# A change to a kernel

A Trainium2 kernel in raw Bass. Each change is traced through the code before it is run; then its result is given, and at the end why.

## The inputs

From the reference program:

~~~python
D_MODEL = 1024
BATCH = 1
SEQ = 1024
DEPTH = 1
DEC_BATCH = 8
DEC_SEQ = 4
PAST_LEN = 2048
PAGE_SIZE = 128
NORM_EPS = 1e-6
GDN_HEADS = 8
GDN_DK = 128
GDN_DV = 128
GDN_CONV = 4
GDN_CHUNK = 64
GDN_QK_WIDTH = GDN_HEADS * GDN_DK
GDN_WIDTH = GDN_HEADS * GDN_DV
GDN_CONV_DIM = 2 * GDN_QK_WIDTH + GDN_WIDTH
SWA_Q_HEADS = 16
SWA_KV_HEADS = 4
SWA_HEAD_DIM = 64
SWA_GROUP = SWA_Q_HEADS // SWA_KV_HEADS
SWA_WIDTH = SWA_Q_HEADS * SWA_HEAD_DIM
SWA_KV_WIDTH = SWA_KV_HEADS * SWA_HEAD_DIM
WINDOW = 128
IN_SIZES = (GDN_QK_WIDTH, GDN_QK_WIDTH, GDN_WIDTH, GDN_WIDTH, GDN_HEADS, GDN_HEADS, SWA_WIDTH, SWA_KV_WIDTH, SWA_KV_WIDTH, D_MODEL, D_MODEL)
IN_DIM = sum(IN_SIZES)
N_GROUPS = 4
EXPERTS_PER_GROUP = 8
N_EXPERTS = N_GROUPS * EXPERTS_PER_GROUP
TOP_K = 2
EXPERT_FF = 512
MOE_BLOCK = 128
kernel_name = 'hybrid_gdn_swa_sink_hmoe_step'
~~~

The reference program's inputs, by name, type and shape:

~~~text
x_prompt: float32 [1, 1024, 1024]
x_sample: float32 [8, 4, 1024]
state_gdn: float32 [1, 8, 8, 128, 128]
state_conv: float32 [1, 8, 3, 3072]
cache_k_win: float32 [1, 8, 128, 4, 64]
cache_v_win: float32 [1, 8, 128, 4, 64]
c_prompt: float32 [1, 1024]
c_sample: float32 [8, 1024]
w_ada: float32 [1, 1024, 6144]
b_ada: float32 [1, 6144]
g_mix_pre: float32 [1, 1024]
g_mix_post: float32 [1, 1024]
g_ffn_pre: float32 [1, 1024]
g_ffn_post: float32 [1, 1024]
w_in: float32 [1, 1024, 7696]
conv_w: float32 [1, 4, 3072]
a_log: float32 [1, 8]
dt_bias: float32 [1, 8]
gdn_norm: float32 [1, 128]
sinks: float32 [1, 16]
w_br_gdn: float32 [1, 1024, 1024]
w_br_swa: float32 [1, 1024, 1024]
w_out: float32 [1, 1024, 1024]
w_group: float32 [1, 1024, 4]
b_group: float32 [1, 4]
w_router: float32 [1, 1024, 32]
b_router: float32 [1, 32]
w_gate: float32 [1, 32, 1024, 512]
w_up: float32 [1, 32, 1024, 512]
w_down: float32 [1, 32, 512, 1024]
~~~

## The kernel

This version passes the check below. Parts that the changes do not touch are left out, as marked.

~~~python
from contextlib import ExitStack
import concourse.bass as bass
from concourse import mybir
ACT = mybir.ActivationFunctionType
ALU = mybir.AluOpType
AX_X = mybir.AxisListType.X
F32 = mybir.dt.float32
F32R = mybir.dt.float32r
I32 = mybir.dt.int32
U32 = mybir.dt.uint32
P = 128
D = 1024
KD = D // P
T = 1024
NB, TS = 8, 4
NS = NB * TS
NT = T // P
TA = T + NS
H, DK = 8, 128
CONV = 4
QH, KVH, DH = 16, 4, 64
GQ = QH // KVH
WIN = 128
NG, EG = 4, 8
NE = NG * EG
FF = 512
# ... lines 27 to 29 left out
CA = 4096
CQB = CA + 2 * H
# ... lines 32 to 39 left out
def kmajor(w):
    return w.rearrange("(k p) n -> p k n", p=P)
# ... lines 42 to 45 left out
class Kit:
    def __init__(self, nc, ctx):
        self.nc, self.ctx = nc, ctx
    def sb(self, name, shape, dt=F32):
        return self.ctx.enter_context(self.nc.sbuf_tensor(name, shape, dt))
    def sb_reused(self, name, shape):
        at = -(-self.nc.sbuf_base // 32) * 32
        raw = self.sb(name, shape)
        return raw, self.nc.alloc_sbuf_tensor_at(name + "_r", shape, F32R, offset=at)
    def psum(self, name, shape=(P, 512)):
        return self.ctx.enter_context(self.nc.psum_tensor(name, list(shape), F32))
    def sem(self, name):
        return self.ctx.enter_context(self.nc.semaphore(name))
# ... lines 59 to 100 left out
def front(nc, c, x_prompt, x_sample, c_prompt, c_sample, w_ada, b_ada, g_pre, w_in, a_log, dt_bias, conv_w, state_conv):
    R = 1 + NB
# ... lines 103 to 112 left out
    with ExitStack() as ctx:
# ... lines 114 to 117 left out
        brow, two = k.sb("ada_bias", [1, 6 * D]), k.sb("ada_two", [1, R])
# ... lines 119 to 130 left out
        B = [k.psum(f"fr_b{n}") for n in range(8)]
# ... lines 132 to 137 left out
        mul, modded, m_turned, m_ready = k.sem("mod_mul"), k.sem("mod_rows_out"), k.sem("mod_turned"), k.sem("mod_T_ready")
# ... lines 139 to 141 left out
        ab_mul, ab_copied, ab_turned, cleared = k.sem("ab_mul"), k.sem("ab_copied"), k.sem("ab_turned"), k.sem("ab_cleared")
        va, vb, vv, vp = k.sem("ab_act"), k.sem("ab_act2"), k.sem("ab_dve"), k.sem("ab_pe")
        src = kmajor(w_ada[0])
        xT = lambda n: B[4 + n // 2][:, (n % 2) * TG:(n % 2 + 1) * TG]
        with nc.Block() as block:
            @block.sync
            def _(sp):
                def load(n):
                    g, kk = divmod(n, KD)
                    sp.dma_start(w[n % RING][:], src[:, kk, g * GC:(g + 1) * GC]).then_inc(w_loaded[n % RING], 16)
# ... lines 152 to 372 left out
def delta_prompt(nc, c, w_in, gdn_norm, out_state):
# ... lines 374 to 380 left out
    with ExitStack() as ctx:
# ... lines 382 to 384 left out
        hh, hl = k.sb("gd_hh", [P, KD, TA], F32R), c.hT_r
# ... lines 386 to 393 left out
        S = k.sb("gd_S", [P, P])
        vn = k.sb("gd_vn", [P, P])
        grp = lambda n: [k.sb(f"gd_{n}{g}", [P, C4]) for g in range(2)]
        E, DT, qd, qkm, AT, Y, YT, T1, k2, kdt, vt = (grp(n) for n in (
            "E", "DT", "qd", "qkm", "AT", "Y", "YT", "T1", "k2", "kdt", "vt"))
        nwT = k2
        am = [[k.sb(f"gd_am{g}{b}", [P, C4]) for b in range(2)] for g in range(2)]
        kt = E
# ... lines 402 to 406 left out
        pv = k.psum("gd_pv")
        sem = k.sem
# ... lines 409 to 412 left out
        halo, staged, qk_taps, qk_proj, qk_evac, v_proj, v_evac, z_proj, z_evac = (sem("gd_" + n) for n in (
# ... lines 414 to 421 left out
        at_out, blocks_in, eyes, cleared, zeros_out, solving, solved, y_out = (sem("gd_" + n) for n in (
            "at_out", "blocks_in", "eyes", "cleared", "zeros_out", "solving", "solved", "y_out"))
        wt, nw, s_zero, vps, vns, sps, ss, o_sq, o_sum, o_log, o_root, o_gate, o_done, stored = (sem("gd_" + n) for n in (
# ... lines 425 to 443 left out
        with nc.Block() as block:
# ... lines 445 to 451 left out
            def _(sp):
                def load(t, j):
                    sp.dma_start(w[t][:], wsrc[:, :, bass.ds(j * P + (CQ, CK, CV, CZ)[t], P)]).then_inc(w_loaded[t], 16)
# ... lines 455 to 526 left out
            def _(act):
# ... lines 528 to 565 left out
                def body(i, nxt):
# ... lines 567 to 600 left out
                    for l in (4, 5, 6):
                        for g in range(2):
# ... lines 603 to 605 left out
                            else:
                                nc.scalar.activation(v4(T1[g][HP:P, :])[:, :, 0:HP], v4(X[g][0][HP:P, :])[:, :, 0:HP], ACT.Copy).then_inc(t1, 1)
                        if l == 4:
                            for g in range(2):
                                act.wait_ge(vturned, i * 2 + g + 1)
                                nc.scalar.activation(vt[g][:], pp[g][:], ACT.Copy, scale=0.5).then_inc(vts, 1)
# ... lines 612 to 615 left out
                    for g in range(2):
                        act.wait_ge(wt, i * 2 + g + 1)
                        nc.scalar.activation(nwT[g][:], pp[g][:], ACT.Copy, scale=-1.0).then_inc(nw, 1)
# ... lines 619 to 624 left out
                    for g in range(2):
                        act.wait_ge(sps, i * 8 + 4 * g + 4)
# ... lines 627 to 638 left out
                for n in range(KD):
                    nc.scalar.activation(hh[:, n, :], c.hT[:, n, :], ACT.Copy).then_inc(h_high, 1)
# ... lines 641 to 657 left out
            def _(dve):
                def conv(t, j, k0, k1):
                    out, n = (qk_conv, j * 8 + t * 4) if t < 2 else (v_conv, j * 4)
                    if k0 == 0:
# ... lines 662 to 664 left out
                        else:
                            dve.wait_ge(staged, j * 2 + 2)
                            dve.wait_ge(v_evac, j * 3 + 3)
                        nc.vector.tensor_scalar(y[t][:], pre[:, t, 0:T], tw[:, t, 0:1], None, ALU.mult).then_inc(out, 1)
                    for a in range(max(k0, 1), k1):
                        dve.wait_ge(out, n + a)
                        nc.vector.scalar_tensor_tensor(y[t][:], pre[:, t, a:a + T], tw[:, t, a:a + 1], y[t][:], ALU.mult, ALU.add).then_inc(out, 1)
# ... lines 672 to 679 left out
                def solve(i):
                    def step(ins, n):
                        ins.then_inc(solving, 1)
# ... lines 683 to 693 left out
                def body(i, nxt):
                    dve.wait_ge(stored, i * 16)
                    nc.vector.memset(S[:], 0.0).then_inc(s_zero, 1)
                    dve.wait_ge(z_tanh, i + 1)
                    nc.vector.scalar_tensor_tensor(z[:], th[2][:], 1.0, zraw[:], ALU.add, ALU.mult).then_inc(z_silu, 1)
                    dve.wait_ge(staged, i * 2 + 2)
# ... lines 700 to 712 left out
                    for g in range(2):
                        nc.vector.tensor_tensor(qd[g][:], y[0][:, g * C4:(g + 1) * C4], T1[g][:], ALU.mult).then_inc(qds, 1)
# ... lines 715 to 719 left out
                        nc.vector.tensor_tensor(qkm[g][:], X[g][1][:], DT[g][:], ALU.mult).then_inc(qds, 1)
# ... lines 721 to 731 left out
                    for l in (4, 5):
# ... lines 733 to 735 left out
                        for g in range(2):
                            dve.wait_ge(yturned, i * 4 + (l - 4) * 2 + g + 1)
                            nc.vector.tensor_copy(YT[g][:], X[g][1][:]).then_inc(yts, 1)
# ... lines 739 to 743 left out
                    for g in range(2):
# ... lines 745 to 747 left out
                        nc.vector.tensor_tensor(corner(YT[g]), corner(YT[g]), corner(X[g][1]), ALU.subtract).then_inc(yts, 1)
                    for ch in range(NT):
                        dve.wait_ge(vps, i * 8 + ch + 1)
                        nc.vector.tensor_scalar(vn[:], pv[:, 0:P], col(BETA, ch), None, ALU.mult).then_inc(vns, 1)
                        dve.wait_ge(sps, i * 8 + ch + 1)
                        nc.vector.scalar_tensor_tensor(S[:], S[:], col(GE, ch), pps[:, 0:P], ALU.mult, ALU.add).then_inc(ss, 1)
# ... lines 754 to 762 left out
                    for g in range(2):
# ... lines 764 to 768 left out
                        nc.vector.scalar_tensor_tensor(qd[g][:], E[g][:], 0.5, DT[g][:], ALU.mult, ALU.mult).then_inc(o_done, 1)
                low(0, 0)
                for n in range(KD):
                    dve.wait_ge(h_high, n + 1)
                    nc.vector.tensor_tensor(hl[:, n, :], c.hT[:, n, :], hh[:, n, :].bitcast(F32), ALU.subtract).then_inc(h_low, 1)
# ... lines 774 to 785 left out
            def _(pe):
# ... lines 787 to 831 left out
                def body(i, nxt):
                    pe.wait_ge(z_evac, i * 3 + 3)
                    pe.wait_ge(staged, i * 2 + 1)
# ... lines 835 to 872 left out
                    for l in (4, 5, 6):
# ... lines 874 to 898 left out
                        for g in range(2):
# ... lines 900 to 902 left out
                            if l < 6:
                                quad(X[g][0], YT[g], T1[g]).then_inc(p2, 1)
# ... lines 905 to 911 left out
                    for g in range(2):
# ... lines 913 to 915 left out
                        quad(pp[g], k2[g], YT[g]).then_inc(wt, 1)
# ... lines 917 to 921 left out
                    for ch in range(NT):
# ... lines 923 to 928 left out
                        nc.tensor.matmul(pv[:, 0:P], nwT[g][:, at], S[:], start=False, stop=True).then_inc(vps, 1)
                        nc.tensor.matmul(X[g][0][:, at], S[:], qd[g][:, at], start=True, stop=False)
                        if nxt:
                            z_unit(3 * ch, i + 1)
                        pe.wait_ge(vns, i * 8 + ch + 1)
                        nc.tensor.matmul(X[g][0][:, at], vn[:], qkm[g][:, at], start=False, stop=True)
                        nc.tensor.matmul(pps[:, 0:P], kdt[g][:, at], vn[:], start=True, stop=True).then_inc(sps, 1)
# ... lines 936 to 942 left out
                for n in range(KD):
                    pe.wait_ge(h_low, n + 1)
                    for u in range(3):
                        for v, (a, b) in enumerate(passes(0, n, slice(u * C3, (u + 1) * C3))):
                            last = nc.tensor.matmul((pps, pv, pp[0])[u][:, 0:C3], a, b, start=(n == 0 and v == 0), stop=(n == KD - 1 and v == 2))
# ... lines 948 to 954 left out
def conv_outputs(nc, c, w_in, out_p, out_s):
    NTL = 3 * H
    R = NB * (CONV - 1)
    with ExitStack() as ctx:
# ... lines 959 to 963 left out
        ps = [k.psum(f"co_s{n}") for n in range(6)]
        pp = k.psum("co_p")
        oa_loaded = k.sem("co_oa_loaded")
        packed, turned, out, stored = k.sem("co_packed"), k.sem("co_turned"), k.sem("co_out"), k.sem("co_stored")
        with nc.Block() as block:
# ... lines 969 to 987 left out
            def _(sp):
                sp.dma_start(c.wkv[:], kmajor(w_in[0])[:, :, CKB:CKB + 2 * KVH * DH]).then_inc(c.kv_loaded, 16)
                sp.dma_start(c.oaT[:, :, 0:T], c.oa_s.rearrange("h p t -> p h t")).then_inc(oa_loaded, 16)
# ... lines 991 to 994 left out
                sp.wait_ge(oa_loaded, 16)
def delta_sample(nc, c, gdn_norm, state_gdn, out_state):
    HS = H * NS
    with ExitStack() as ctx:
        k = Kit(nc, ctx)
        y = k.sb("ds_y", [P, 3 * H, NB, TS])
        tmp = k.sb("ds_tmp", [P, 3 * H, NB, TS])
        sq = k.sb("ds_sq", [P, 2 * HS])
        gn = k.sb("ds_gn", [P, 1])
        zt = k.sb("ds_zt", [P, HS])
        EG = k.sb("ds_EG", [P, HS])
        qd = k.sb("ds_qd", [P, HS])
        nwT = k.sb("ds_nwT", [P, HS])
# ... lines 1008 to 1046 stand in the diff
                def step(ins):
                    n[0] += 1
                    ins.then_inc(pools, 1)
                    pool.wait_ge(pools, n[0])
                step(nc.gpsimd.memset(bm[:], 1.0))
                step(nc.gpsimd.affine_select(out=bm[:], in_=bm[:], compare_op=ALU.is_ge, fill=0.0, base=0, pattern=[[-TS, NB], [1, NS]], channel_multiplier=0))
                step(nc.gpsimd.affine_select(out=bm[:], in_=bm[:], compare_op=ALU.is_ge, fill=0.0, base=TS - 1, pattern=[[TS, NB], [-1, NS]], channel_multiplier=0))
                step(nc.gpsimd.memset(cm[:], 1.0))
# ... lines 1055 to 1083 stand in the diff
                act.wait_ge(act_s, 4)
                nc.scalar.activation(sq[:], sq[:], ACT.Exp, scale=-0.5).then_inc(act_s, 1)
                act.wait_ge(pes, 2)
# ... lines 1087 to 1092 stand in the diff
                nc.scalar.activation(nwT[:], B[0][:, 0:HS], ACT.Copy, scale=-1.0).then_inc(act_s, 1)
                act.wait_ge(sps, 2 * H)
                nc.scalar.activation(osq[:], pO[:, 0:HS], ACT.Square).then_inc(act_s, 1)
                act.wait_ge(pes, 9)
                nc.scalar.activation(r[:], B[7][:, 0:HS], ACT.Ln, scale=1.0 / DK, bias=c.bias[:, 0:1]).then_inc(act_s, 1)
                act.wait_ge(act_s, 11)
                nc.scalar.activation(r[:], r[:], ACT.Exp, scale=-0.5).then_inc(act_s, 1)
            @block.vector
            def _(dve):
                n = [0]
                def step(ins):
                    n[0] += 1
                    ins.then_inc(vec, 1)
                    dve.wait_ge(vec, n[0])
                taps = c.taps[:].rearrange("p s h j -> p (s h) j")
                tap = lambda j: taps[:, :, j:j + 1].unsqueeze(3).to_broadcast([P, 3 * H, NB, TS])
# ... lines 1109 to 1121 left out
                step(nc.vector.tensor_tensor(qd[:], yf[:, 0:HS], EG[:], ALU.mult))
# ... lines 1123 to 1126 left out
                step(nc.vector.tensor_tensor(h3(AT[:]), h3(AT[:]), par(c.beta).to_broadcast([NS, H, NS]), ALU.mult))
                step(nc.vector.tensor_tensor(qkm[:], B[3][0:NS, 0:HS], DT[:], ALU.mult))
                step(nc.vector.tensor_tensor(h3(a0[:]), h3(AT[:]), m8(c.levels[:, 0]), ALU.mult))
                step(nc.vector.tensor_tensor(h3(a1[:]), h3(AT[:]), m8(c.levels[:, 1]), ALU.mult))
                step(nc.vector.tensor_tensor(h3(YT[:]), m8(c.ident[:]), h3(a0[:]), ALU.subtract))
                dve.wait_ge(kvT, 1)
                for m in range(2):
                    at = slice(m * 512, (m + 1) * 512)
                    step(nc.vector.tensor_copy(kt[:, at], B[4 + m][0:NS, :]))
                    step(nc.vector.tensor_scalar(vt[:, at], B[6 + m][0:NS, :], 0.5, None, ALU.mult))
                step(nc.vector.tensor_tensor(h3(k2[:]), h3(kt[:]), par(c.eg).to_broadcast([NS, H, P]), ALU.mult))
                step(nc.vector.tensor_tensor(h3(kdt[:]), h3(kt[:]), par(c.kd).to_broadcast([NS, H, P]), ALU.mult))
                dve.wait_ge(pes, 5)
# ... lines 1140 to 1157 stand in the diff
                dve.wait_ge(act_s, 12)
                step(nc.vector.scalar_tensor_tensor(c.oaT[:, :, T:TA], h3(o1[:]), 0.5, h3(r[:]), ALU.mult, ALU.mult))
            @block.tensor
            def _(pe):
                def heads(f):
                    for h in range(H):
                        last = f(h, slice(h * NS, (h + 1) * NS))
                    last.then_inc(pes, 1)
# ... lines 1166 to 1185 stand in the diff
                        last = nc.tensor.transpose(B[4 + 2 * s + h // 4][0:NS, (h % 4) * P:(h % 4 + 1) * P], yf[:, at:at + NS], c.ident[:])
# ... lines 1187 to 1217 stand in the diff
    KV = KVH * DH
    with ExitStack() as ctx:
# ... lines 1220 to 1235 stand in the diff
                    at = slice(s * TS, (s + 1) * TS)
                    sp.dma_start(outs[8][0, s, WIN - TS:WIN].rearrange("w h d -> w (h d)"), c.ks[at, 0:KV]).then_inc(stored, 16)
                    sp.dma_start(outs[9][0, s, WIN - TS:WIN].rearrange("w h d -> w (h d)"), c.ks[at, KV:2 * KV]).then_inc(stored, 16)
                sp.wait_ge(stored, 16 * (2 + 2 * NB))
                sp.wait_ge(old, 32)
            @block.gpsimd
            def _(pool):
# ... lines 1243 to 1272 stand in the diff
    SCALE = DH ** -0.5
    with ExitStack() as ctx:
        k = Kit(nc, ctx)
        wq = [k.sb(f"wp_wq{u}", [P, KD, GQ * DH]) for u in range(2)]
        wk = [k.sb(f"wp_wk{u}", [P, KD, 2 * DH]) for u in range(2)]
        qT = k.sb("wp_qT", [P, 2, T])
        kT = k.sb("wp_kT", [P, WIN + T])
        vh = k.sb("wp_vh", [P, NT + 1, DH])
        mask = k.sb("wp_mask", [P, 2, W2])
        nsink = k.sb("wp_nsink", [P, QH])
        nsh = k.sb("wp_nsh", [P, GQ])
        s = [k.sb(f"wp_s{b}", [P, GQ, W2]) for b in range(2)]
        pt = [[k.sb(f"wp_pt{b}{m}", [P, C4]) for m in range(2)] for b in range(2)]
        mx, nm, es, sm, den, rd = ([k.sb(f"wp_{n}{b}", [P, GQ]) for b in range(2)] for n in ("mx", "nm", "es", "sm", "den", "rd"))
        pv, pj = k.psum("wp_values"), k.psum("wp_proj_psum")
        sc = [[k.psum(f"wp_s{b}{m}_psum") for m in range(2)] for b in range(2)]
        tp = [k.psum(f"wp_t{m}") for m in range(2)]
        w_loaded = [k.sem(f"wp_w_loaded{u}") for u in range(2)]
        sk_loaded, made, staged, proj, evacs = (k.sem("wp_" + n) for n in ("sk_loaded", "made", "staged", "proj", "evac"))
        scored, masked, maxed, negged, sunk, exped, es_done, denned, recip, normed, turned, t_act, t_dve, pvs, outs_, nsk = (k.sem("wp_" + n) for n in (
            "scored", "masked", "maxed", "negged", "sunk", "exped", "es_done", "denned", "recip", "normed", "turned", "t_act", "t_dve", "pv", "out", "nsk"))
        src = kmajor(w_in[0])
        PROJ = 6
        def heads(eng, body):
            with eng.Fori(0, KVH - 1) as i:
                body(i, True)
            body(KVH - 1, False)
        with nc.Block() as block:
            @block.sync
            def _(sp):
                sp.dma_start(nsink[:], sinks.to_broadcast([P, QH])).then_inc(sk_loaded, 16)
                def load(u, j):
                    sp.dma_start(wq[u][:], src[:, :, bass.ds(j * GQ * DH + CQB, GQ * DH)]).then_inc(w_loaded[u], 16)
                    for m in range(2):
                        sp.dma_start(wk[u][:, :, m * DH:(m + 1) * DH], src[:, :, bass.ds(j * DH + CKB, DH)]).then_inc(w_loaded[u], 16)
                for u in range(2):
                    load(u, 0)
                with sp.Fori(0, KVH - 1) as i:
                    for u in range(2):
                        sp.wait_ge(proj, i * PROJ + 3 + 3 * u)
                        load(u, i + 1)
            @block.gpsimd
            def _(pool):
                steps = [nc.gpsimd.memset(kT[:, 0:WIN], 0.0), nc.gpsimd.memset(mask[:], 0.0)]
                n = 0
                for ins in steps:
                    n += 1
                    ins.then_inc(made, 1)
# ... lines 1321 to 1326 left out
                with pool.Fori(0, KVH) as i:
                    pool.wait_ge(outs_, i * NT)
                    nc.gpsimd.tensor_copy(vh[:], c.vtok[:, :, bass.ds(i * DH, DH)]).then_inc(staged, 1)
                    for q in range(NT):
# ... lines 1331 to 1333 left out
                        nc.gpsimd.tensor_tensor(s[b][:], s[b][:], rd[b][:].unsqueeze(2).to_broadcast([P, GQ, W2]), ALU.mult).then_inc(normed, 1)
            @block.scalar
            def _(act):
                def evac(n, t, u):
                    act.wait_ge(proj, n + 1)
                    dst = qT[:, t, u * C4:(u + 1) * C4] if t < 2 else kT[:, WIN + u * C4:WIN + (u + 1) * C4]
                    nc.scalar.activation(dst, pj[:], ACT.Copy).then_inc(evacs, 1)
                def body(i, nxt):
                    def ptcopy(q):
                        act.wait_ge(turned, i * NT + q + 1)
                        act.wait_ge(pvs, (i * NT + q - 1) if q >= 1 else i * NT)
                        nc.scalar.activation(pt[q % 2][0][:], tp[0][:], ACT.Copy).then_inc(t_act, 1)
# ... lines 1346 to 1365 left out
            def _(dve):
# ... lines 1367 to 1370 left out
                with dve.Fori(0, KVH) as i:
                    nc.vector.tensor_copy(nsh[:], nsink[:, bass.ds(i * GQ, GQ)]).then_inc(nsk, 1)
# ... lines 1373 to 1376 left out
                    def outcopy(q):
                        dve.wait_ge(pvs, i * NT + q + 1)
                        nc.vector.tensor_copy(c.obT[:, bass.ds(i * 2, 2), q * P:(q + 1) * P], pv[:, 0:2 * P].rearrange("p (t q) -> p t q", t=2)).then_inc(outs_, 1)
                    for q in range(NT):
# ... lines 1381 to 1384 left out
                        for m in range(2):
                            nc.vector.scalar_tensor_tensor(s[b][:].rearrange("p (t a) k -> p a t k", a=2)[:, m], sc[b][m][:].rearrange("p (g k) -> p g k", g=2), SCALE,
                                                           mask[:, min(q, 1), :].unsqueeze(1).to_broadcast([P, 2, W2]), ALU.mult, ALU.add).then_inc(masked, 1)
# ... lines 1388 to 1406 left out
            def _(pe):
# ... lines 1408 to 1415 left out
                def body(i, nxt):
# ... lines 1417 to 1431 left out
                    def values(q):
                        pe.wait_ge(t_act, i * NT + q + 1)
                        pe.wait_ge(t_dve, i * NT + q + 1)
                        pe.wait_ge(outs_, i * NT + q)
                        if q == 0:
                            pe.wait_ge(staged, i + 1)
                        for par in range(2):
                            for m in range(2):
                                last = nc.tensor.matmul(pv[par * DH:(par + 1) * DH, 0:2 * P], vh[:, q + m, :],
                                                        pt[q % 2][m][:].rearrange("p (t a q) -> p t a q", t=2, a=2)[:, :, par, :], start=(m == 0), stop=(m == 1))
                        last.then_inc(pvs, 1)
# ... lines 1443 to 1460 left out
def window_sample(nc, c, cache_k, cache_v, sinks):
    KV = KVH * DH
# ... lines 1463 to 1465 left out
    with ExitStack() as ctx:
# ... lines 1467 to 1481 left out
        B = [k.psum(f"ws_b{n}") for n in range(8)]
        loaded = [k.sem(f"ws_loaded{b}") for b in range(2)]
# ... lines 1484 to 1486 left out
        with nc.Block() as block:
            @block.sync
            def _(sp):
                with nc.allow_non_contiguous_dma(reason="16 sinks"):
                    sp.dma_start(sk[:], sinks.rearrange("a (n g) -> (a g) n", g=GQ)).then_inc(sk_loaded, 16)
                for b in range(2):
                    at = slice(b * HB, (b + 1) * HB)
                    sp.dma_start(kc[b][:], cache_k[0, at].rearrange("b w h d -> w b (h d)")).then_inc(loaded[b], 16)
                    sp.dma_start(vc[b][:], cache_v[0, at].rearrange("b w h d -> w b (h d)")).then_inc(loaded[b], 16)
            @block.gpsimd
            def _(pool):
                n = [0]
                def step(ins):
                    n[0] += 1
                    ins.then_inc(pools, 1)
# ... lines 1502 to 1515 left out
            def _(pe):
# ... lines 1517 to 1526 left out
                for b in range(2):
                    pe.wait_ge(loaded[b], 32)
# ... lines 1529 to 1557 left out
            def _(act):
                for b in range(2):
# ... lines 1560 to 1565 left out
                    nc.scalar.activation(ptc[:].rearrange("p h q -> p (h q)"), B[6][:], ACT.Copy).then_inc(acts, 1)
                    nc.scalar.activation(ptn[:].rearrange("p h q -> p (h q)"), B[7][0:NS, :], ACT.Copy).then_inc(acts, 1)
            @block.vector
            def _(dve):
                n = [0]
                def step(ins):
                    n[0] += 1
                    ins.then_inc(vec, 1)
# ... lines 1574 to 1604 left out
def merge(nc, c, w_in, w_br_gdn, w_br_swa):
    G = 3
    R = TA // G
    FT = D // P
    STEPS = G * FT
    with ExitStack() as ctx:
# ... lines 1611 to 1618 left out
        stored = [k.sem(f"mg_stored{b}") for b in range(2)]
        w_high, w_low, x_round, x_low, x_high, x_high_b, mul, tanhed, halved, added, cleared, padded = (k.sem("mg_" + n) for n in (
# ... lines 1621 to 1638 left out
        with nc.Block() as block:
            @block.sync
            def _(sp):
                def load(q, at):
                    src, c0 = sources[q]
                    sp.dma_start(wl[q][:], src[:, :, bass.ds(at + c0, P)]).then_inc(w_loaded[q], 16)
                def load_next(s, at):
                    for q in range(4):
                        sp.wait_ge(mul, s * 4 + (q + 1))
# ... lines 1648 to 1658 left out
            def _(pool):
                nc.gpsimd.memset(zero[:], 0.0).then_inc(cleared, 1)
                pool.wait_ge(cleared, 1)
                pool.dma_start(c_merged[:, :, TA:(NT + 1) * P], zero[:, 0:KD * (P - NS)].rearrange("p (k q) -> p k q", k=KD)).then_inc(padded, 16)
                pool.dma_start(c.yb[NE * P:NSLOT].rearrange("(b p) d -> p b d", p=P), zero[:].unsqueeze(1).to_broadcast([P, NOV, D])).then_inc(padded, 16)
# ... lines 1664 to 1772 left out
def out_project(nc, c, x_prompt, x_sample, w_out, g_post, g_pre, w_group, b_group, w_router, b_router):
    NL = NG + NE
    with ExitStack() as ctx:
# ... lines 1776 to 1784 left out
        x, hb, hT = ([k.sb(f"op_{n}{b}", [P, D]) for b in range(2)] for n in ("x", "h", "hT"))
# ... lines 1786 to 1794 left out
        cleared, mixed, squared, logged, rooted, us, x1s, vs, h2s, turned, t_act, t_dve, routed, l_out = (k.sem("op_" + n) for n in (
# ... lines 1796 to 1957 left out
def route(nc, c, w_gate, w_up, w_down):
    NT1 = NT + 1
    L = c.logits
    with ExitStack() as ctx:
# ... lines 1962 to 1965 left out
        E = k.sb("rt_E", [P, NT1, NE])
# ... lines 1967 to 2114 left out
def experts(nc, c, w_gate, w_up, w_down):
    with ExitStack() as ctx:
# ... lines 2117 to 2125 left out
        th, two, gu = (k.sb("ex_" + n, [P, FF]) for n in ("th", "two", "gu"))
# ... lines 2127 to 2130 left out
        x_loaded, stored = ([k.sem(f"ex_{n}{b}") for b in range(2)] for n in ("x_loaded", "stored"))
# ... lines 2132 to 2150 left out
        with nc.Block() as block:
            @block.sync
            def _(sp):
                def load(e, b, u):
                    sp.dma_start(unit_tile(wl[b][u], u), expert_unit(w_gate, w_up, w_down, u, e)).then_inc(w_loaded[b][u], 16)
# ... lines 2156 to 2334 left out
def overflow_experts(nc, c, g_post, w_gate, w_up, w_down):
    with ExitStack() as ctx:
# ... lines 2337 to 2342 left out
        th, two, gu, actT = (k.sb("ov_" + n, [P, FF]) for n in ("th", "two", "gu", "actT"))
# ... lines 2344 to 2346 left out
        w_loaded, x_loaded, stored, idxs, turned, t_act, t_dve, ups, tanhed, twos, prods, aturned, a_out, downed, y_act, y_dve = (k.sem("ov_" + n) for n in (
            "w_loaded", "x_loaded", "stored", "idx", "turned", "t_act", "t_dve", "up", "tanhed", "two", "prod", "aturned", "a_out", "downed", "y_act", "y_dve"))
# ... lines 2349 to 2435 left out
def combine(nc, c, y_prompt, y_sample):
    WAYS = 4
    N9 = NT + 1
    with ExitStack() as ctx:
# ... lines 2440 to 2445 left out
        loaded, stored = ([k.sem(f"cb_{n}{b}") for b in range(WAYS)] for n in ("loaded", "stored"))
# ... lines 2447 to 2562 left out
    c.ident, c.ones, c.upper, c.before = (k.sb(n, [P, P]) for n in ("ident", "ones", "upper", "before"))
# ... lines 2564 to 2581 left out
            c.hpar = k.sb("hpar", [P, 6, H, NT + 1])
# ... lines 2583 to 2595 left out
                c.vtok = kw.sb("vtok", [P, NT + 1, KVH * DH])
                kv = ExitStack()
                kw = Kit(nc, kv)
                c.wkv = kw.sb("wkv", [P, KD, 2 * KVH * DH])
# ... lines 2600 to 2603 left out
                c.ks = kw.sb("ks", [NS, 2 * KVH * DH])
                c.qs = kw.sb("qs", [NS, QH * DH])
# ... lines 2606 to 2639 left out
~~~

## The check

Each version is built for the chip and then run in the instruction-level simulator with its race detector on. The run must end, and the outputs must be finite and agree with the reference within bounds. A version can fail by a data race, a semaphore race, a deadlock, NaN or inf, wrong values, a read of memory that it has not written, or a refusal by the build. The simulator fills memory that was never written with NaN and refuses most reads of bytes that still belong to an earlier tile. The race detector takes semaphore waits and drains, with what follows from them, as order. Queue order serves between TensorE's matmuls and transposes, except in the row-tile case below; on another engine it does not order a compute instruction's write after an earlier compute instruction's read, whatever the distance. It also counts as data races, when nothing orders them, two engines on one PSUM bank and 32-partition quadrant, reads included; two matmuls from different row tiles of one tiling mode into one bank and quadrant; and two Pool instructions in which different Q7 cores both read or both write the same 16 partitions, the cores being counted from each operand's start partition. A wait on an engine's compute instruction covers its earlier compute instructions. Most reads of SBUF or PSUM bytes last written under another tensor's name are refused, padding included.

## Change 1, to the kernel above

~~~diff
--- before.py
+++ after.py
@@ -1008,39 +1008,48 @@
         bm = k.sb("ds_blockmask", [P, NB, NS])
         cm = k.sb("ds_colmask", [NS, NB])
         E, DT, AT, qkm, a0, a1, Y, YT, T1 = (k.sb(f"ds_{n}", [NS, HS]) for n in ("E", "DT", "AT", "qkm", "a0", "a1", "Y", "YT", "T1"))
-        kt, k2, kdt, vt = (k.sb(f"ds_{n}", [NS, H * P]) for n in ("kt", "k2", "kdt", "vt"))
+        kt, k2, vt = (k.sb(f"ds_{n}", [NS, H * P]) for n in ("kt", "k2", "vt"))
+        kdt = kt
         o1, r, osq = (k.sb(f"ds_{n}", [P, HS]) for n in ("o1", "r", "osq"))
-        S = [k.sb(f"ds_S{b}", [P, NB, P]) for b in range(2)]
+        WAYS = 4
+        VT = NT - 1
+        S = [k.sb(f"ds_S{b}", [P, NB, P]) for b in range(WAYS)]
         nwm = [k.sb(f"ds_nwm{b}", [P, NB, NS]) for b in range(2)]
-        yth = [k.sb(f"ds_yth{b}", [NS, NS]) for b in range(2)]
-        kdh = [k.sb(f"ds_kdh{b}", [NS, P]) for b in range(2)]
-        vth = [k.sb(f"ds_vth{b}", [NS, P]) for b in range(2)]
         vn = [k.sb(f"ds_vn{b}", [NS, P]) for b in range(2)]
         vnm = [k.sb(f"ds_vnm{b}", [NS, NB, P]) for b in range(2)]
         B = [k.psum(f"ds_b{n}") for n in range(8)]
         pv, pS, pO = [B[0], B[1]], [[B[2], B[3]], [B[4], B[5]]], B[6]
         gn_loaded, vec, act_s, pes, pools = k.sem("ds_gn_loaded"), k.sem("ds_dve"), k.sem("ds_act"), k.sem("ds_pe"), k.sem("ds_pool")
-        s_loaded = [k.sem(f"ds_s_loaded{b}") for b in range(2)]
+        s_loaded, s_stored = ([k.sem(f"ds_s_{n}{b}") for b in range(WAYS)] for n in ("loaded", "stored"))
         kvT = k.sem("ds_kv_turned")
-        staged, vps, vns, vms, sps, decayed, updated, stored = (k.sem("ds_" + n) for n in (
-            "staged", "vp", "vn", "vm", "sp", "decayed", "updated", "stored"))
+        staged, vps, vns, vms, sps, decayed, updated = (k.sem("ds_" + n) for n in (
+            "staged", "vp", "vn", "vm", "sp", "decayed", "updated"))
         v_mul, v_out = k.sem("ds_values_mul"), k.sem("ds_values_out")
+        VB = (4, 5, 6, 7, 4, 0, 1)
         yf = y[:].rearrange("p n b r -> p (n b r)")
         h3 = lambda ap, q=NS: ap.rearrange("p (h q) -> p h q", h=H)
         par = lambda ap: ap[0:NS, :, NT:NT + 1]
         m8 = lambda ap: ap[0:NS, 0:NS].unsqueeze(1).to_broadcast([NS, H, NS])
+        def pairs():
+            return [(i, [(2 * i + b, b, (2 * i + b) % WAYS, (2 * i + b) // WAYS) for b in range(2)]) for i in range(H // 2)]
         with nc.Block() as block:
             @block.sync
             def _(sp):
+                def load(h):
+                    sp.dma_start(S[h % WAYS][:], state_gdn[0, :, h].rearrange("s k v -> k s v")).then_inc(s_loaded[h % WAYS], 16)
+                for h in range(WAYS):
+                    load(h)
                 sp.dma_start(gn[:], gdn_norm.rearrange("a d -> d a")).then_inc(gn_loaded, 16)
-                with sp.Fori(0, H // 2) as i:
-                    for b in range(2):
-                        sp.wait_ge(stored, i * 32)
-                        sp.dma_start(S[b][:], state_gdn[0, :, bass.ds(i * 2 + b, 1)].rearrange("s a k v -> (a k) s v")).then_inc(s_loaded[b], 16)
-                    for b in range(2):
-                        sp.wait_ge(updated, i * 4 + b * 2 + 2)
-                        sp.dma_start(out_state[0, :, bass.ds(i * 2 + b, 1)].rearrange("s a k v -> (a k) s v"), S[b][:]).then_inc(stored, 16)
-                sp.wait_ge(stored, 16 * H)
+                for i, two in pairs():
+                    for h, b, w, u in two:
+                        sp.wait_ge(updated, 2 * h + 2)
+                        sp.dma_start(out_state[0, :, h].rearrange("s k v -> k s v"), S[w][:]).then_inc(s_stored[w], 16)
+                    for h, b, w, u in two:
+                        if h + WAYS < H:
+                            sp.wait_ge(s_stored[w], 16 * (u + 1))
+                            load(h + WAYS)
+                for w in range(WAYS):
+                    sp.wait_ge(s_stored[w], 16 * (H // WAYS))
             @block.gpsimd
             def _(pool):
                 n = [0]
@@ -1055,29 +1064,36 @@
                 step(nc.gpsimd.affine_select(out=cm[:], in_=cm[:], compare_op=ALU.is_ge, fill=0.0, base=0, pattern=[[-TS, NB]], channel_multiplier=1))
                 step(nc.gpsimd.affine_select(out=cm[:], in_=cm[:], compare_op=ALU.is_ge, fill=0.0, base=TS - 1, pattern=[[TS, NB]], channel_multiplier=-1))
                 pool.wait_ge(act_s, 9)
-                with pool.Fori(0, H // 2) as i:
-                    for b in range(2):
-                        hh = i * 2 + b
-                        pool.wait_ge(sps, i * 4)
-                        nc.gpsimd.tensor_tensor(nwm[b][:], bm[:], nwT[:, bass.ds(hh * NS, NS)].unsqueeze(1).to_broadcast([P, NB, NS]), ALU.mult).then_inc(staged, 1)
-                        nc.gpsimd.tensor_copy(yth[b][:], YT[:, bass.ds(hh * NS, NS)]).then_inc(staged, 1)
-                        nc.gpsimd.tensor_copy(kdh[b][:], kdt[:, bass.ds(hh * P, P)]).then_inc(staged, 1)
-                        nc.gpsimd.tensor_copy(vth[b][:], vt[:, bass.ds(hh * P, P)]).then_inc(staged, 1)
-                    for b in range(2):
-                        hh = i * 2 + b
+                def stage(i, two):
+                    for hh, b, w, u in two:
+                        if i:
+                            pool.wait_ge(vps, (i - 1) * 2 + b + 1)
+                        nc.gpsimd.tensor_tensor(nwm[b][:], bm[:], nwT[:, hh * NS:(hh + 1) * NS].unsqueeze(1).to_broadcast([P, NB, NS]), ALU.mult).then_inc(staged, 1)
+                def decay(i, two):
+                    for hh, b, w, u in two:
                         pool.wait_ge(sps, i * 4 + b * 2 + 2)
-                        nc.gpsimd.tensor_tensor(S[b][:], S[b][:], EG[:, bass.ds(hh * NS, NS)].rearrange("p (s r) -> p s r", r=TS)[:, :, TS - 1:TS].to_broadcast([P, NB, P]), ALU.mult).then_inc(decayed, 1)
+                        nc.gpsimd.tensor_tensor(S[w][:], S[w][:], EG[:, hh * NS:(hh + 1) * NS].rearrange("p (s r) -> p s r", r=TS)[:, :, TS - 1:TS].to_broadcast([P, NB, P]), ALU.mult).then_inc(decayed, 1)
+                groups = pairs()
+                stage(*groups[0])
+                for i, two in groups:
+                    if i + 1 < H // 2:
+                        stage(*groups[i + 1])
+                    decay(i, two)
             @block.scalar
             def _(act):
-                for t in range(NT - 1):
-                    act.wait_ge(v_mul, t + 1)
-                    nc.scalar.activation(c.vtok[:, t + 1, :], B[4 + t % 4][:, 0:KVH * DH], ACT.Copy).then_inc(v_out, 1)
+                def values(n):
+                    act.wait_ge(v_mul, n + 1)
+                    nc.scalar.activation(c.vtok[:, n + 1, :], B[VB[n]][:, 0:KVH * DH], ACT.Copy).then_inc(v_out, 1)
+                for t in range(2):
+                    values(t)
                 act.wait_ge(vec, 7)
                 nc.scalar.activation(tmp[:], y[:], ACT.Tanh, scale=0.5).then_inc(act_s, 1)
                 nc.scalar.activation(zt[:], c.zS[:], ACT.Tanh, scale=0.5).then_inc(act_s, 1)
                 nc.scalar.preload_act_table_set('natural_log_exp_and_others')
+                values(2)
                 act.wait_ge(vec, 8)
                 nc.scalar.activation(sq[:], yf[:, 0:2 * HS], ACT.Square).then_inc(act_s, 1)
+                values(3)
                 act.wait_ge(pes, 1)
                 nc.scalar.activation(sq[:, 0:HS], B[0][:, 0:HS], ACT.Ln, scale=float(DK), bias=c.bias[:, 2:3])
                 nc.scalar.activation(sq[:, HS:2 * HS], B[0][:, HS:2 * HS], ACT.Ln, bias=c.bias[:, 1:2]).then_inc(act_s, 1)
@@ -1087,6 +1103,8 @@
                 nc.scalar.activation(EG[:], B[1][:, 0:HS], ACT.Exp).then_inc(act_s, 1)
                 act.wait_ge(vec, 12)
                 nc.scalar.activation(DT[:], E[:], ACT.Exp).then_inc(act_s, 1)
+                for n in range(4, VT):
+                    values(n)
                 act.wait_ge(pes, 6)
                 nc.scalar.activation(T1[:], B[2][0:NS, 0:HS], ACT.Copy).then_inc(act_s, 1)
                 act.wait_ge(pes, 8)
@@ -1140,18 +1158,17 @@
                 step(nc.vector.tensor_tensor(h3(Y[:]), m8(c.ident[:]), h3(B[2][0:NS, 0:HS]), ALU.subtract))
                 dve.wait_ge(pes, 7)
                 step(nc.vector.tensor_tensor(YT[:], YT[:], B[3][0:NS, 0:HS], ALU.subtract))
-                with dve.Fori(0, H // 2) as i:
-                    for b in range(2):
-                        hh = i * 2 + b
-                        dve.wait_ge(vps, i * 2 + b + 1)
-                        nc.vector.tensor_scalar(vn[b][:], pv[b][0:NS, 0:P], c.hpar[0:NS, 2, bass.ds(hh, 1), NT:NT + 1].rearrange("p a t -> p (a t)"), None, ALU.mult).then_inc(vns, 1)
-                        dve.wait_ge(vns, i * 2 + b + 1)
+                for i, two in pairs():
+                    for hh, b, w, u in two:
+                        dve.wait_ge(vps, hh + 1)
+                        nc.vector.tensor_scalar(vn[b][:], pv[b][0:NS, 0:P], c.hpar[0:NS, 2, hh, NT:NT + 1], None, ALU.mult).then_inc(vns, 1)
+                        dve.wait_ge(vns, hh + 1)
                         nc.vector.tensor_tensor(vnm[b][:], vn[b][:].unsqueeze(1).to_broadcast([NS, NB, P]), cm[:].unsqueeze(2).to_broadcast([NS, NB, P]), ALU.mult).then_inc(vms, 1)
-                    for b in range(2):
-                        dve.wait_ge(decayed, i * 2 + b + 1)
+                    for hh, b, w, u in two:
+                        dve.wait_ge(decayed, hh + 1)
                         for m in range(2):
                             at = slice(m * 4, (m + 1) * 4)
-                            nc.vector.tensor_tensor(S[b][:, at, :], S[b][:, at, :], pS[b][m][:].rearrange("p (s v) -> p s v", s=4), ALU.add).then_inc(updated, 1)
+                            nc.vector.tensor_tensor(S[w][:, at, :], S[w][:, at, :], pS[b][m][:].rearrange("p (s v) -> p s v", s=4), ALU.add).then_inc(updated, 1)
                 dve.wait_ge(gn_loaded, 16)
                 dve.wait_ge(act_s, 10)
                 step(nc.vector.scalar_tensor_tensor(o1[:], pO[:, 0:HS], gn[:, 0:1], zt[:], ALU.mult, ALU.mult))
@@ -1166,20 +1183,22 @@
                 q = lambda h: yf[:, h * NS:(h + 1) * NS]
                 kk = lambda h: yf[:, HS + h * NS:HS + (h + 1) * NS]
                 pe.wait_ge(c.kv_loaded, 16)
-                for t in range(NT - 1):
-                    if t >= 4:
-                        pe.wait_ge(v_out, t - 3)
+                def values(t):
                     for n in range(KD):
-                        last = nc.tensor.matmul(B[4 + t % 4][:, 0:KVH * DH], c.hT[:, n, t * P:(t + 1) * P], c.wkv[:, n, KVH * DH:2 * KVH * DH],
+                        last = nc.tensor.matmul(B[VB[t]][:, 0:KVH * DH], c.hT[:, n, t * P:(t + 1) * P], c.wkv[:, n, KVH * DH:2 * KVH * DH],
                                                 start=(n == 0), stop=(n == KD - 1))
                     last.then_inc(v_mul, 1)
+                for t in range(4):
+                    values(t)
                 pe.wait_ge(act_s, 3)
                 nc.tensor.matmul(B[0][:], c.ones[:], sq[:], start=True, stop=True).then_inc(pes, 1)
                 heads(lambda h, at: nc.tensor.matmul(B[1][:, at], c.hpar[0:NS, 0, h, NT:NT + 1].to_broadcast([NS, P]), c.seq_upper[:], start=True, stop=True))
+                pe.wait_ge(v_out, 1)
+                values(4)
                 pe.wait_ge(vec, 10)
-                pe.wait_ge(v_out, NT - 1)
                 heads(lambda h, at: nc.tensor.matmul(B[2][0:NS, at], kk(h), kk(h), start=True, stop=True))
                 heads(lambda h, at: nc.tensor.matmul(B[3][0:NS, at], kk(h), q(h), start=True, stop=True))
+                pe.wait_ge(v_out, 5)
                 for s in range(2):
                     for h in range(H):
                         at = (s + 1) * HS + h * NS
@@ -1187,31 +1206,36 @@
                 last.then_inc(kvT, 1)
                 pe.wait_ge(vec, 20)
                 heads(lambda h, at: nc.tensor.matmul(B[2][0:NS, at], a0[:, at], c.ident[0:NS, 0:NS], start=True, stop=True))
+                for t in range(5, VT):
+                    values(t)
                 pe.wait_ge(vec, 27)
                 heads(lambda h, at: nc.tensor.matmul(B[2][0:NS, at], a1[:, at], Y[:, at], start=True, stop=True))
                 pe.wait_ge(act_s, 8)
                 heads(lambda h, at: nc.tensor.matmul(B[3][0:NS, at], T1[:, at], YT[:, at], start=True, stop=True))
                 pe.wait_ge(vec, 28)
+                pe.wait_ge(v_out, 6)
                 heads(lambda h, at: nc.tensor.matmul(B[0][:, at], k2[:, h * P:(h + 1) * P], YT[:, at], start=True, stop=True))
                 pe.wait_ge(act_s, 9)
-                with pe.Fori(0, H // 2) as i:
-                    for b in range(2):
-                        hh = i * 2 + b
-                        pe.wait_ge(staged, i * 8 + b * 4 + 4)
-                        pe.wait_ge(vns, i * 2)
-                        pe.wait_ge(s_loaded[b], i * 16 + 16)
+                pe.wait_ge(v_out, VT)
+                for i, two in pairs():
+                    for hh, b, w, u in two:
+                        pe.wait_ge(staged, hh + 1)
+                        if i:
+                            pe.wait_ge(vns, i * 2)
+                        pe.wait_ge(s_loaded[w], 16 * (u + 1))
                         for s in range(NB):
-                            nc.tensor.matmul(pv[b][0:NS, 0:P], nwm[b][:, s, :], S[b][:, s, :], start=(s == 0), stop=False)
-                        nc.tensor.matmul(pv[b][0:NS, 0:P], yth[b][:], vth[b][:], start=False, stop=True).then_inc(vps, 1)
-                    for b in range(2):
-                        hh = i * 2 + b
-                        pe.wait_ge(vms, i * 2 + b + 1)
-                        pe.wait_ge(updated, i * 4)
+                            nc.tensor.matmul(pv[b][0:NS, 0:P], nwm[b][:, s, :], S[w][:, s, :], start=(s == 0), stop=False)
+                        nc.tensor.matmul(pv[b][0:NS, 0:P], YT[:, hh * NS:(hh + 1) * NS], vt[:, hh * P:(hh + 1) * P], start=False, stop=True).then_inc(vps, 1)
+                    for hh, b, w, u in two:
+                        pe.wait_ge(vms, hh + 1)
+                        if i:
+                            pe.wait_ge(updated, i * 4)
                         for s in range(NB):
-                            nc.tensor.matmul(pO[:, bass.ds(hh * NS + s * TS, TS)], S[b][:, s, :], qd[:, bass.ds(hh * NS + s * TS, TS)], start=(s == 0), stop=False, skip_group_check=True)
-                        nc.tensor.matmul(pO[:, bass.ds(hh * NS, NS)], vn[b][:], qkm[:, bass.ds(hh * NS, NS)], start=False, stop=True, skip_group_check=True)
+                            at = slice(hh * NS + s * TS, hh * NS + (s + 1) * TS)
+                            nc.tensor.matmul(pO[:, at], S[w][:, s, :], qd[:, at], start=(s == 0), stop=False, skip_group_check=True)
+                        nc.tensor.matmul(pO[:, hh * NS:(hh + 1) * NS], vn[b][:], qkm[:, hh * NS:(hh + 1) * NS], start=False, stop=True, skip_group_check=True)
                         for m in range(2):
-                            nc.tensor.matmul(pS[b][m][:], kdh[b][:], vnm[b][:, m * 4:(m + 1) * 4, :].rearrange("p s v -> p (s v)"), start=True, stop=True).then_inc(sps, 1)
+                            nc.tensor.matmul(pS[b][m][:], kdt[:, hh * P:(hh + 1) * P], vnm[b][:, m * 4:(m + 1) * 4, :].rearrange("p s v -> p (s v)"), start=True, stop=True).then_inc(sps, 1)
                 pe.wait_ge(act_s, 10)
                 nc.tensor.matmul(B[7][:, 0:HS], c.ones[:], osq[:], start=True, stop=True).then_inc(pes, 1)
 def window_tokens(nc, c, w_in, cache_k, cache_v, outs):
@@ -1220,16 +1244,17 @@
         k = Kit(nc, ctx)
         wq = k.sb("wt_wq", [P, KD, QH * DH])
         klast = k.sb("wt_klast", [P, KV])
-        b = [k.psum(f"wt_b{n}") for n in range(4)]
-        q_loaded, mul, out, stored, old, cleared = (k.sem("wt_" + n) for n in ("q_loaded", "mul", "out", "stored", "old", "cleared"))
-        N = 4
+        b = [k.psum(f"wt_b{n}") for n in range(2)]
+        q_loaded = [k.sem(f"wt_q_loaded{n}") for n in range(2)]
+        mul, out, stored, old, cleared = (k.sem("wt_" + n) for n in ("mul", "out", "stored", "old", "cleared"))
         with nc.Block() as block:
             @block.sync
             def _(sp):
-                sp.dma_start(wq[:], kmajor(w_in[0])[:, :, CQB:CQB + QH * DH]).then_inc(q_loaded, 16)
+                for n in range(2):
+                    sp.dma_start(wq[:, 4 * n:4 * n + 4, :], kmajor(w_in[0])[:, 4 * n:4 * n + 4, CQB:CQB + QH * DH]).then_inc(q_loaded[n], 16)
                 for n, cache in ((8, cache_k), (9, cache_v)):
                     sp.dma_start(outs[n][0, :, 0:WIN - TS].rearrange("b w h d -> b w (h d)"), cache[0, :, TS:WIN].rearrange("b w h d -> b w (h d)")).then_inc(old, 16)
-                sp.wait_ge(out, N)
+                sp.wait_ge(out, 2)
                 sp.dma_start(outs[4][0, 0].rearrange("w h d -> w (h d)"), klast[:]).then_inc(stored, 16)
                 sp.dma_start(outs[5][0, 0].rearrange("w h d -> w (h d)"), c.vtok[:, NT, :]).then_inc(stored, 16)
                 for s in range(NB):
@@ -1243,30 +1268,25 @@
                 nc.gpsimd.memset(c.vtok[:, 0, :], 0.0).then_inc(cleared, 1)
             @block.tensor
             def _(pe):
-                for t in range(N):
-                    if t == 2:
-                        pe.wait_ge(q_loaded, 16)
-                    for n in range(KD):
-                        if t == 0:
-                            ins = (b[t][:], c.hT[:, n, T - P:T], c.wkv[:, n, :])
-                        elif t == 1:
-                            ins = (b[t][0:NS, :], c.hT[:, n, T:TA], c.wkv[:, n, :])
-                        else:
-                            ins = (b[t][0:NS, :], c.hT[:, n, T:TA], wq[:, n, (t - 2) * 512:(t - 1) * 512])
-                        last = nc.tensor.matmul(*ins, start=(n == 0), stop=(n == KD - 1))
-                    last.then_inc(mul, 1)
+                for n in range(KD):
+                    last = nc.tensor.matmul(b[0][:], c.hT[:, n, T - P:T], c.wkv[:, n, :], start=(n == 0), stop=(n == KD - 1))
+                last.then_inc(mul, 1)
+                for n in range(KD):
+                    if n % 4 == 0:
+                        pe.wait_ge(q_loaded[n // 4], 16)
+                    for m in range(3):
+                        a = c.wkv[:, n, :] if m == 0 else wq[:, n, (m - 1) * 512:m * 512]
+                        last = nc.tensor.matmul(b[1][32 * m:32 * m + NS, :], c.hT[:, n, T:TA], a, start=(n == 0), stop=(n == KD - 1))
+                last.then_inc(mul, 1)
             @block.vector
             def _(dve):
-                for t in range(N):
-                    dve.wait_ge(mul, t + 1)
-                    if t == 0:
-                        nc.vector.tensor_copy(klast[:], b[t][:, 0:KV])
-                        ins = nc.vector.tensor_copy(c.vtok[:, NT, :], b[t][:, KV:2 * KV])
-                    elif t == 1:
-                        ins = nc.vector.tensor_copy(c.ks[:], b[t][0:NS, :])
-                    else:
-                        ins = nc.vector.tensor_copy(c.qs[:, (t - 2) * 512:(t - 1) * 512], b[t][0:NS, :])
-                    ins.then_inc(out, 1)
+                dve.wait_ge(mul, 1)
+                nc.vector.tensor_copy(klast[:], b[0][:, 0:KV])
+                nc.vector.tensor_copy(c.vtok[:, NT, :], b[0][:, KV:2 * KV]).then_inc(out, 1)
+                dve.wait_ge(mul, 2)
+                nc.vector.tensor_copy(c.ks[:], b[1][0:NS, :]).then_inc(out, 1)
+                for m in range(2):
+                    nc.vector.tensor_copy(c.qs[:, m * 512:(m + 1) * 512], b[1][32 * (m + 1):32 * (m + 1) + NS, :])
 def window_prompt(nc, c, w_in, sinks):
     C4 = 4 * P
     W2 = 2 * WIN
~~~

### Trace

1. The hunks, in order.
- Buffers and names: `kdt = kt`; `S` goes from 2 to 4 tiles; `yth`, `kdh` and `vth` go; `VT = 7`; `VB = (4, 5, 6, 7, 4, 0, 1)`; per-way `s_loaded` and `s_stored`; `stored` goes.
- SP: the runtime loop becomes unrolled loads and stores over four ways.
- Pool: `stage(i+1)` runs ahead of `decay(i)`; three copies per head go; `staged` counts 1 per head, not 4.
- ACT: the seven `values` evacuations are spread out.
- DVE: the loop is unrolled; `S[w]` replaces `S[b]`.
- PE: value products are spread over banks 4 to 7, 4, 0 and 1; the head loop is unrolled and reads `YT`, `vt` and `kdt` directly.
- `window_tokens`: two banks instead of four; `q_loaded` is split in two; three products share `b[1]` at partitions 0, 32 and 64.

2. Space. `S` adds 2 × 8 × 128 × 4 = 8192 bytes per partition. `kdt` gives back 4096, `yth` 256, `kdh` 1024 and `vth` 1024. The net growth is 1792 bytes. The whole total cannot be formed from the printed lines, and the growth is small.

3. Does the alias `kdt = kt` destroy a value still needed? `k2` is `h3(kt[:])` times `c.eg`, and `step` waits for it. Then `step(... h3(kdt[:]), h3(kt[:]) ...)` rewrites the tile elementwise in place. No printed later line wants the old `kt`. With `YT` first written at vec 20, the copies of `kt` and `vt` are 21 to 24, `k2` 25, `kdt` 26, `Y` 27 and the final `YT` 28, which fits PE's waits on 20, 27 and 28. PE waits `vec` 28 before the head loop, so its direct reads of `kdt`, `vt` and `YT` follow their writes.

4. Value products on PE. Trips 0 to 3 fill banks 4 to 7 with no wait. ACT evacuates 0 and 1, runs the two Tanh, evacuates 2, runs Square (`act_s` 3), then evacuates 3. PE waits `act_s` 3 only after all four products, so ACT's waits on `v_mul` 3 and 4 are met.
Product 4 rewrites bank 4 after `v_out` 1, the evacuation of trip 0. PE then waits `v_out` 5 before transposing into banks 4 to 7; that covers trips 0 to 4, every use of those banks.

5. Could `v_out` 5 deadlock? ACT reaches `values(4)` after DT, behind `vec` 12. PE can by then issue everything up to `pes` 4, since it needs `vec` 10 for that. DVE waits `kvT` only after `YT`, vec 20, so vec 12 lies in front of `kvT`. ACT therefore gets to `values(4)`, whose product PE issued before its `vec` 10 wait. No cycle closes there.
Next PE waits `vec` 20, posts `pes` 5 and runs products 5 and 6 before `vec` 27. DVE's 27 needs `pes` 5, already issued. ACT evacuates 5 and 6, then waits `pes` 6, which PE posts after `vec` 27. This also advances.

6. Banks 0 and 1 for products 5 and 6. Bank 0 held the sums of squares, read by the two Ln with `act_s` 4. Bank 1 was read for `EG`, and the `qd` step, earlier than vec 20, multiplies by `EG[:]`. Some DVE waits on `act_s` are left out, but these steps consume those results and PE waits `vec` 20. Afterwards `pe.wait_ge(v_out, 6)` stands before the `k2` products into bank 0, and `pe.wait_ge(v_out, VT)` before `pv[1]` in bank 1. `act_s` 9 covers ACT's `nwT` read of bank 0.

7. Pool staging. `staged` order is heads 0, 1, then 2, 3 before `decay(0)`. PE waits `hh + 1`: 1, 2, 3, 4, up to 8. For i = 1, `stage` waits `vps` 1 and 2; the matmuls reading `nwm[b]` precede that increment on PE. For i = 3 it waits 5 and 6. PE's `vps` for a group needs that group's `staged`, `s_loaded` and earlier `vns` only, so staging ahead cannot block. Every operand starts at partition 0, so the same Q7 core serves the same partitions.

8. DVE and PE inside the loop. PE rewrites `pv[b]` after `vns` 2i: 2, 4, 6. It rewrites `pS` after `updated` 4i. DVE rewrites `vn[b]` for group i+1 after `vps` 2(i+1)+b+1; PE issues that after the matmuls of group i that read `vn[b]` and `vnm[b]`, and PE had waited `vms` for group i, so DVE's own earlier read of `vn[b]` is ordered too. While DVE adds from banks 2 and 3, PE may write 4 and 5: different banks. DVE's add for group 0 needs `decayed` 1 and 2, which need `sps` 2 and 4, which need only group 0's `vms`.

9. The four ways of `S`. Head 0 is loaded (`s_loaded[0]` 16), read by PE, scaled after `sps` 2, added after `decayed` 1, and stored after `updated` 2. SP then waits `s_stored[0]` 16 and loads head 4, bringing `s_loaded[0]` to 32, which PE awaits with u = 1. Head 7 uses way 3 and `updated` 16, exactly 8 heads × 2. The second load follows PE's wait for 16 through the chain sps, decayed, updated and the store, so no increment is out of order with a wait. The final wait of 32 per way matches two stores. The DMA page of the Trainium skill asks for one semaphore per in-flight slot, and each way has its own.

10. Output bank 6. Per head, `start=(s == 0)` clears the bits of the bank and the later column blocks overwrite, then `vn` with `qkm` adds onto all 32 columns. Earlier heads keep their data, since only bits are cleared. Heads run one after another, so no partial sum is open across a clear. ACT reads it after `sps` 16. `c.hpar[0:NS, 2, hh, NT:NT + 1]` is `[32, 1]`, as a scalar needs.

11. `window_tokens` on PE. For n = 0, the three matmuls into `b[1]` all have `start=True`. Do they clear one another? Outputs are partitions 0 to 31, 32 to 63 and 64 to 95. The Trainium skill's page "PSUM — Partial Sum Buffer" states that groups in different quadrants of one bank are independent, so each clear stays in its own quadrant. The contraction spans 128 partitions each time, so the row tile is the same, and different column tiles may share a bank. The start partitions 32 and 64 are legal column positions. A check on open groups is not printed; the zero regions are disjoint. The waits fall at n = 0 and 4, before the `wq` half that each reads.

12. `window_tokens` on DVE. `mul` 1 and 2 follow the last matmul of each bank. `out` 2 is posted by the `c.ks` copy and covers `klast` and `vtok` before it; SP stores exactly those three. The two `c.qs` copies post nothing. Does a reader miss them? No printed line inside this block reads `c.qs`; the sample-window reader is a later block. In the passing code the `cleared` memset of `c.vtok[:, 0, :]` has no printed waiter here either, so a later block depends on the block end to order it; the block-end code itself is not printed. The copies read one quadrant of PSUM and write another of SBUF, with one tensor input each, so the two-SBUF-input hazard does not arise.

13. Weighing. No count, bank reuse or slot reuse traced fails. The riskiest new access is the trio of open groups in `b[1]`, closed by the slice `b[1][32 * m:32 * m + NS, :]`, which keeps each in its own quadrant. Next is product 5 in bank 0, closed by `pe.wait_ge(v_out, 6)`. What remains open is a group check and the end-of-block ordering of `c.qs`. The forecast is a pass.

Verdict before the run: it passes the check (chance of passing: 82 in 100).

### Result

The version passed the check. It also gave the right result on a Trainium2 chip.

## Why change 1 passed

A near version failed with a semaphore race:

~~~text
SemaphoreRace: PE (I-3900) waits for semaphore $148 wt_q_loaded >= 16, which can be met by SP (I-3861) (incremented it to 16) and also by SP (I-3862) (incremented it to 32): on hardware the wait may pass after either.
~~~

From that version to this one:

~~~diff
--- before.py
+++ after.py
@@ -1246,10 +1246,11 @@
         klast = k.sb("wt_klast", [P, KV])
         b = [k.psum(f"wt_b{n}") for n in range(2)]
-        q_loaded, mul, out, stored, old, cleared = (k.sem("wt_" + n) for n in ("q_loaded", "mul", "out", "stored", "old", "cleared"))
+        q_loaded = [k.sem(f"wt_q_loaded{n}") for n in range(2)]
+        mul, out, stored, old, cleared = (k.sem("wt_" + n) for n in ("mul", "out", "stored", "old", "cleared"))
         with nc.Block() as block:
             @block.sync
             def _(sp):
                 for n in range(2):
-                    sp.dma_start(wq[:, 4 * n:4 * n + 4, :], kmajor(w_in[0])[:, 4 * n:4 * n + 4, CQB:CQB + QH * DH]).then_inc(q_loaded, 16)
+                    sp.dma_start(wq[:, 4 * n:4 * n + 4, :], kmajor(w_in[0])[:, 4 * n:4 * n + 4, CQB:CQB + QH * DH]).then_inc(q_loaded[n], 16)
                 for n, cache in ((8, cache_k), (9, cache_v)):
                     sp.dma_start(outs[n][0, :, 0:WIN - TS].rearrange("b w h d -> b w (h d)"), cache[0, :, TS:WIN].rearrange("b w h d -> b w (h d)")).then_inc(old, 16)
@@ -1273,5 +1274,5 @@
                 for n in range(KD):
                     if n % 4 == 0:
-                        pe.wait_ge(q_loaded, 16 * (n // 4 + 1))
+                        pe.wait_ge(q_loaded[n // 4], 16)
                     for m in range(3):
                         a = c.wkv[:, n, :] if m == 0 else wq[:, n, (m - 1) * 512:m * 512]
~~~

The place most easily broken is the split load of `wq`. Two DMAs are in flight together, and PE starts on the first half before the second is known to have landed. What keeps it right is one semaphore per half: `q_loaded = [k.sem(f"wt_q_loaded{n}") for n in range(2)]`, each DMA incrementing `q_loaded[n]`, and PE waiting `q_loaded[n // 4]` for 16 at n = 0 and n = 4. Only one DMA can meet each wait.

The near version put both DMAs on one `q_loaded` and waited for 16, then 32. The message names that pair: the PE wait (I-3900) for `>= 16` can be met by SP I-3861 or by SP I-3862, so it does not show that `wq[:, 0:4, :]` is there. That rule is the message's. The Trainium skill's DMA page gives the cause on the chip: each DMA's 16 comes from engines that finish independently, so two DMAs sharing a semaphore can fill a count of 16 between them, and it prescribes one semaphore per in-flight slot.

The `S` ways follow the same rule: `s_loaded[w]` and `s_stored[w]` carry one DMA at a time, since `load(h + WAYS)` comes after the store's wait.

The three groups in `b[1]` occupy separate quadrants.

The trace in hindsight. Right forecast, but the near version's risk was barely examined. Step 1 notes that `q_loaded` is split in two; step 11 places the waits at n = 0 and 4 without asking which DMA could meet each. Step 9 stated the deciding rule, for the `S` ways only.

Step 7 is false in "needs that group's `staged`, `s_loaded` and earlier `vns` only": PE's queue puts group 2's `vps` behind group 1's `vms` waits and `updated` 4, which needs `decayed` 2. It still cannot block, because `decay(0)` comes before `stage(2)`.

Steps 5 and 6 lean partly on left-out DVE lines. The run settles the open doubts of step 13: the groups in `b[1]` were accepted, and the `c.qs` ordering passed; the chip result was also right.

To carry over. When one load is split into several DMAs in flight together so that a consumer can start on the first part, check that each part has its own semaphore, or that the next DMA is ordered after the consumer's wait on the previous one or after the previous one's completion, for example by a wait for it on the issuing engine.
